# A change to a kernel

A Trainium2 kernel in Tile. Each change is traced through the code before it is run; then its result is given, and at the end why.

## The inputs

From the reference program:

~~~python
D_MODEL = 1024
BATCH = 1
SEQ = 512
DEPTH = 1
D_RNN = 1280
RNN_BLOCKS = 10
RNN_BW = D_RNN // RNN_BLOCKS
CONV_W = 4
LRU_C = 8.0
N_HEADS = 8
HEAD_DIM = 128
D_ATT = N_HEADS * HEAD_DIM
KV_RANK = 256
IDX_HEADS = 8
IDX_DIM = 64
TOPK_MAX = 256
Q_BLOCK = 128
IDX_SCALE = IDX_DIM ** -0.5 * IDX_HEADS ** -0.5
ATT_SCALE = HEAD_DIM ** -0.5
N_GROUPS = 4
EXP_PER_GROUP = 8
N_EXPERTS = N_GROUPS * EXP_PER_GROUP
TOP_K_INNER = 2
D_EXPERT = 512
MOE_BLOCK = 128
N_BRANCH = 2
EPS = 1e-6
SPLITS = (D_RNN, D_RNN, D_ATT, KV_RANK, IDX_HEADS * IDX_DIM, IDX_DIM, IDX_HEADS, N_BRANCH * D_MODEL)
D_IN = sum(SPLITS)
DEPTH_2 = 2
GRID_W = 64
NA_HEADS = 8
NA_HEAD_DIM = 64
NA_WIDTH = NA_HEADS * NA_HEAD_DIM
NA_WIN_ROWS = 8
NA_WIN_COLS = 16
NA_COL_BLOCK = NA_WIN_COLS
NA_KEY_COL_BLOCK = 2 * NA_WIN_COLS
DIFF_HEADS = 4
DIFF_HEAD_DIM = 64
DIFF_QK_WIDTH = DIFF_HEADS * 2 * DIFF_HEAD_DIM
DIFF_V_WIDTH = DIFF_HEADS * 2 * DIFF_HEAD_DIM
MLA_HEADS = 8
MLA_NOPE_DIM = 64
MLA_V_DIM = 64
def setup_inputs(seed=0):
    out = dict(first_inputs(seed))
    for name, value in second_inputs(seed + 1).items():
        if name != "x":
            out[name + "_2"] = value
    return out
def setup_inputs(seed=0):
    import zlib
    import numpy as np
    out = dict(_drawn_inputs(seed))
    spreads = {}
    factors = {'b_mod': 3.206,
     'norm1_g': 5.235,
     'conv_b': 6.79,
     'b_rg_a': 8.0,
     'b_rg_x': 8.0,
     'kv_norm_g': 8.0,
     'norm2_g': 7.306,
     'b_group': 7.373,
     'b_expert': 8.0,
     'final_g': 5.48,
     'b_gate_2': 8.0,
     'na_rpb_2': 8.0,
     'diff_lambda_2': 6.224,
     'diff_subln_g_2': 8.0,
     'mla_q_norm_g_2': 8.0,
     'mla_kv_norm_g_2': 8.0,
     'w_mla_qb_2': 5.013,
     'w_mla_kvb_2': 2.988}
    for name, (base, spread) in spreads.items():
        noise = np.random.default_rng([zlib.crc32(name.encode()), seed]).standard_normal(out[name].shape)
        drawn = base * np.exp(spread * noise) if base else spread * noise
        out[name] = __import__('jax').numpy.asarray(drawn.astype(out[name].dtype))
    for name, factor in factors.items():
        out[name] = (out[name] * factor).astype(out[name].dtype)
    return out
~~~

## The kernel

This version passes the check below. Parts that the changes do not touch are left out, as marked.

~~~python
import math
from contextlib import ExitStack
import numpy as np
import concourse.bass as bass
import concourse.tile as tile
from concourse import mybir
from concourse.bass import ds
F32 = mybir.dt.float32
F32R = mybir.dt.float32r
BF16 = mybir.dt.bfloat16
I32 = mybir.dt.int32
AF = mybir.ActivationFunctionType
OP = mybir.AluOpType
AX = mybir.AxisListType.X
PSUM = bass.MemoryType.PSUM
DRAM = bass.MemoryType.DRAM
T = 512
D = 1024
NEG = -1e30
ALPHA = 4.0 ** 0.25
D_FF = 2816
SHIFT = 20.0
# ... lines 23 to 53 left out
def build(ctx, tc, I, out, dbg=None):
    nc = tc.nc
    V, S, G, PE = nc.vector, nc.scalar, nc.gpsimd, nc.tensor
    cp = ctx.enter_context(tc.tile_pool(name="cp", bufs=1))
    sb = ctx.enter_context(tc.tile_pool(name="sb", bufs=1))
    pp = ctx.enter_context(tc.tile_pool(name="pp", bufs=1, space=PSUM))
    dr = ctx.enter_context(tc.tile_pool(name="dr", bufs=1, space=DRAM))
    load = nc.sync.dma_start
    NB = dict(PG=24, PT=6, SG=5, SA=7, LO=4, RAW=3, WH=3, WL=3, SM=24)
    uid = [0]
    def t_(shape, dt, tag, name):
        uid[0] += 1
        return sb.tile(shape, dt, tag=tag, bufs=NB[tag], name=f"{name}_{uid[0]}")
    def pg(name, dt=F32R, shape=(128, 2, 512)):
        return t_(list(shape), dt, "PG", name)
    def pt_(name, dt=F32R, shape=(128, 2, 512)):
        return t_(list(shape), dt, "PT", name)
    def weave(*streams):
        live = [[g, n, 0] for g, n in streams]
        while live:
            s = min(live, key=lambda e: e[2] / e[1])
            s[2] += 1
            try:
                next(s[0])
            except StopIteration:
                live.remove(s)
# ... lines 80 to 94 left out
    def sg(name, w=512, dt=F32):
        return t_([128, w], dt, "SG", name)
    def sa(name, w=512, dt=F32):
        return t_([128, w], dt, "SA", name)
    def sm(name, w, dt=F32):
        return t_([128, w], dt, "SM", name)
    def mmp(name, tag="mm"):
        uid[0] += 1
        return pp.tile([128, 512], F32, tag=tag, bufs=dict(mm=4, tr=3, po=1)[tag], name=f"{name}_{uid[0]}")
    def trp(name):
        return mmp(name, "tr")
    def const(name, shape, dt=F32):
        return cp.tile(list(shape), dt, name=name)
    def f(ap):
        return ap.bitcast(F32)
    def split(hi, lo, src, eng=None):
        S.copy(hi, src)
        (eng or V).tensor_tensor(lo, src, f(hi), OP.subtract)
    def split_sb(hi, lo, src):
        V.tensor_copy(hi, src)
        V.tensor_tensor(lo, src, f(hi), OP.subtract)
# ... lines 116 to 147 left out
    def rsqrt(v, n):
        y = sm("rsy", n)
        S.activation(y, v, AF.Abs_reciprocal_sqrt)
        t = sm("rst", n)
        V.tensor_tensor(t, y, y, OP.mult)
        V.scalar_tensor_tensor(t, t, -0.5, v, OP.mult, OP.mult)
        V.scalar_tensor_tensor(t, t, 1.5, y, OP.add, OP.mult)
        return t
# ... lines 156 to 170 left out
    def bn_part(src, st=None, j=0, k=1):
        if st is None:
            st = sm("bst", 6 * k)
        V.bn_stats(st[:, 6 * j:6 * j + 6], src)
        return st
    def bn_done(st):
        mv = sm("bmv", 2)
        V.bn_aggr(mv, st.rearrange("p (a b) -> p a b", b=6))
        return mv
    def bn(src, n):
        k = -(-n // 512)
        st = None
        for j in range(k):
            st = bn_part(src[:, j * 512:min(n, j * 512 + 512)], st, j, k)
        return bn_done(st)
    def rms_stat(src, n, eps):
        return rms_of(bn(src, n), eps)
    def rms_of(mv, eps):
        v = sm("msq", 1)
        V.scalar_tensor_tensor(v, mv[:, 0:1], mv[:, 0:1], mv[:, 1:2], OP.mult, OP.add)
        V.tensor_scalar(v, v, eps, None, OP.add)
        return rsqrt(v, 1)
    def ln_stat(mv, v):
        r = rsqrt(v, 1)
        nm = sm("bnm", 1)
        V.scalar_tensor_tensor(nm, mv[:, 0:1], -1.0, r, OP.mult, OP.mult)
        return r, nm
    def transposed(tiles, name, evac):
        w = tiles[0].shape[1]
        for k in range(w // 128):
            b = trp(f"{name}{k}")
            for i in range(4):
                PE.transpose(b[:, i * 128:(i + 1) * 128], tiles[i][:, k * 128:(k + 1) * 128], ident)
            evac(k, b)
    def affine_pages(tiles, gcol, bcol, name):
        pages = []
        def ev(k, b):
            s = sg("aff")
            if bcol is None:
                S.activation(s, b, AF.Copy, scale=gcol[:, k:k + 1])
            else:
                S.activation(s, b, AF.Identity, bias=bcol[:, k:k + 1], scale=gcol[:, k:k + 1])
            p = pg(name)
            split_sb(p[:, 0], p[:, 1], s)
            pages.append(p)
        transposed(tiles, name, ev)
        return pages
    def groups(kt, g):
        n = -(-kt // g)
        base, r = divmod(kt, n)
        o, k = [], 0
        for i in range(n):
            w = base + (1 if i < r else 0)
            o.append((k, w))
            k += w
        return o
    def mm3(ps, l, r, start, stop):
        mmk(ps, [(l, r)], start, stop)
    def mmk(ps, pairs, start, stop):
        for n, (l, r) in enumerate(pairs):
            PE.matmul(ps, l[0], r[1], start=start and n == 0, stop=False)
            PE.matmul(ps, l[1], r[0], start=False, stop=False)
        for n, (l, r) in enumerate(pairs):
            PE.matmul(ps, l[0], r[0], start=False, stop=stop and n == len(pairs) - 1)
    def stacked_k(src, name, view=lambda t: t):
        p = pg(name)
        for m in range(2):
            own, other = slice(64 * m, 64 * m + 64), slice(64 - 64 * m, 128 - 64 * m)
            S.copy(view(p[own, m]), src[own])
            V.tensor_tensor(view(p[other, m]), src[own], f(view(p[own, m])), OP.subtract)
        return p
    def stacked_q(src, name):
        p = pg(name)
        lo = t_([128, 2, 512], F32R, "LO", name)
        for m in range(2):
            own, other = slice(64 * m, 64 * m + 64), slice(64 - 64 * m, 128 - 64 * m)
            S.copy(p[own, m], src[own])
            V.tensor_tensor(lo[own, m], src[own], f(p[own, m]), OP.subtract)
            G.tensor_copy(lo[other, m], f(lo[own, m]))
            G.tensor_copy(p[other, m], f(p[own, m]))
        return p, lo
    def mm_stacked(ps, q, k, m, cols):
        PE.matmul(ps, q[1][:, m, cols], k, start=True, stop=False)
        PE.matmul(ps, q[0][:, m, cols], k, start=False, stop=True)
    class FM:
        def __init__(self, W, xs, base, end, eng=None):
            self.eng = eng
            self.W, self.xs, self.base, self.end = W, xs, base, end
            self.kgs = groups(len(xs), 8)
            self.cur = -1
        def fetch(self, c0):
            gi = (c0 - self.base) // 256
            if gi != self.cur:
# ... lines 264 to 268 left out
                for k0, g in self.kgs:
                    r = t_([128, g, gw], F32, "RAW", "raw")
                    load(r, self.W[k0 * 128:(k0 + g) * 128, g0:g0 + gw].rearrange("(k p) n -> p k n", p=128))
                    self.raws.append(r)
            return c0 - self.g0
        def early(self, cols, name="fm"):
            o = []
            for fm, c0 in cols:
                o0 = fm.fetch(c0)
                hi = t_([128, 8, 128], F32R, "WH", "wh")
                lo = t_([128, 8, 128], F32R, "WL", "wl")
                split(hi, lo, fm.raws[0][:, :, o0:o0 + 128], fm.eng)
                o.append((mmp(name), hi, lo))
            for tk in (slice(0, 256), slice(256, 512)):
                for ps, hi, lo in o:
                    mmk(ps[:, tk], [((hi[:, k], lo[:, k]), (x[:, 0, tk], x[:, 1, tk])) for k, x in enumerate(self.xs)], True, True)
            return [ps for ps, _, _ in o]
        def tile(self, c0, w=128, name="fm"):
            o = self.fetch(c0)
            ps = mmp(name)
            kt = len(self.xs)
            for (k0, g), raw in zip(self.kgs, self.raws):
                hi = t_([128, g, w], F32R, "WH", "wh")
                lo = t_([128, g, w], F32R, "WL", "wl")
                split(hi, lo, raw[:, :, o:o + w], self.eng)
                xs = self.xs[k0:k0 + g]
                mmk(ps[0:w, :], [((hi[:, k], lo[:, k]), (x[:, 0], x[:, 1])) for k, x in enumerate(xs)],
                    k0 == 0, k0 + g == kt)
            return ps
    class TM:
        def __init__(self, kt, W, c0, n, name="tm", lead=0, tail=0):
            self.kt, self.W, self.c0, self.n, self.name, self.lead, self.tail = kt, W, c0, n, name, lead, tail
            gr = 2048 // n
            raws = [(k, min(gr, kt - k)) for k in range(0, kt, gr)] if n == 512 else groups(kt, gr)
            self.pieces = [(k0, k1, g1) for k0, g in raws for k1, g1 in groups(g, 1024 // n)]
            self.size = dict(raws)
            self.raw = {}
            for p in self.pieces[:lead]:
                self.fetch(p[0])
            self.first = None
        def fetch(self, k0):
            n, g = self.n, self.size[k0]
            if k0 not in self.raw:
                self.raw[k0] = t_([128, g, n], F32, "RAW", "raw")
                load(self.raw[k0], self.W[k0 * 128:(k0 + g) * 128, self.c0:self.c0 + n].rearrange("(k p) n -> p k n", p=128))
            return self.raw[k0]
        def piece(self, p, page=None):
            k0, k1, g1 = p
            raw = self.fetch(k0)
            if page is not None:
                hi, lo = page("wh"), page("wl")
            else:
                hi = t_([128, g1, self.n], F32R, "WH", "wh")
                lo = t_([128, g1, self.n], F32R, "WL", "wl")
            split(hi, lo, raw[:, k1:k1 + g1, :])
            return k0 + k1, g1, hi, lo
        def prepare(self):
            if self.first is None:
                self.first = [self.piece(p) for p in self.pieces[:self.lead]]
            return self
        def run(self, xs, evac, nxt=None):
            n, kt = self.n, self.kt
            pss = [None] * 4
            def products(i, k, g, hi, lo):
                if pss[i] is None:
                    pss[i] = mmp(f"{self.name}{i}")
                tk = slice(i * 128, (i + 1) * 128)
                mmk(pss[i][:, 0:n], [((xs[k + m][:, 0, tk], xs[k + m][:, 1, tk]), (hi[:, m], lo[:, m])) for m in range(g)],
                    k == 0, k + g == kt)
            end = len(self.pieces) - self.tail
            self.prepare()
            if self.lead:
                for i in range(4):
# ... lines 342 to 357 left out
    def dense_tm_g(xs, W, c0, n, evac, name="tm", **k):
        yield from TM(len(xs), W, c0, n, name, **k).run(xs, evac)
    def lagging(gen, later, lag=1):
        for _ in gen:
            while len(later) > lag:
                later.pop(0)()
        while later:
            later.pop(0)()
    def dense_tm(*a, **k):
        for _ in dense_tm_g(*a, **k):
            pass
# ... lines 369 to 391 left out
    PLAN = [(1, 1, 1, 1), (0, 0, 0, 0), (1, 1, 0, 0), (1, 1, 1, 1)]
    def mod_weights(j):
        raws = []
        k0 = 0
        while k0 < 8:
            big = PLAN[j][k0 // 2]
            g = 4 if big else 2
            raw = t_([128, g, 2, 256], F32, "RAW" if big else "PT", "raw")
            for t in range(2):
                load(raw[:, :, t], w_mod[k0 * 128:(k0 + g) * 128, t * 1024 + j * 256:t * 1024 + (j + 1) * 256]
# ... lines 402 to 405 left out
    def index_weights(j):
        raw = pg("qiw", F32)
        load(raw, w_in[j * 256:(j + 1) * 256, 3840:4352].rearrange("(k p) n -> p k n", p=128))
        return raw
    def modulation(j, raws):
        acc = sa("macc")
        a2 = acc.rearrange("p (t n) -> p t n", t=2)
        for k in range(8):
            src = raws[k]
            if k == 0:
                V.tensor_scalar(a2, src, csil[:, 0:1], None, OP.mult)
            else:
                V.scalar_tensor_tensor(a2, src, csil[:, k:k + 1], a2, OP.mult, OP.add)
        return acc
    def modulated_input(j, acc):
        ps = trp("modc")
        for m in range(4):
            PE.matmul(ps[:, m:m + 1], acc[:, m * 128:(m + 1) * 128], ones[:, 0:1], start=True, stop=True)
        c2 = slice(2 * j, 2 * j + 2)
        V.tensor_tensor(modc[:, c2], ps[:, 0:2], col["b_mod"][:, c2], OP.add)
# ... lines 426 to 437 left out
    def index_queries(j, raw):
        hi = t_([128, 2, 512], F32R, "WH", "wh")
        lo = t_([128, 2, 512], F32R, "WL", "wl")
        split(hi, lo, raw, G)
        for m in range(4):
            cs = slice(m * 128, m * 128 + 128)
            mmk(qps[m], [((hi[:, t, cs], lo[:, t, cs]), (uT[2 * j + t][:, 0], uT[2 * j + t][:, 1])) for t in range(2)],
                j == 0, j == 3)
# ... lines 446 to 461 left out
    def ev_ckv(i, ps):
        r = rms_stat(ps, 256, 1e-6)
        c = sg("chat", 256)
        S.activation(c, ps, AF.Copy, scale=r)
        chat.append(c)
# ... lines 467 to 469 left out
    ps = fm.tile(4352, 72)
# ... lines 471 to 504 left out
    def top_k(r0, r1):
        for r in range(r0, r1):
            for i in range(1, 4):
                m8 = sm("m8", 8)
                V.max(m8, sel[i])
                V.match_replace(sel[i], m8, sel[i], -3e38)
                yield
        if r1 == 16:
            for i in range(1, 4):
                V.tensor_scalar(sel[i], sel[i], -1e38, NEG, OP.is_gt, OP.mult)
# ... lines 515 to 541 left out
    gate_d = dr.tile([16, 128, 512], F32, name="gate_d")
    gT = []
    def gate(d):
        pga = fma.tile(4424 + 128 * d)
        th = sg("ga")
        S.activation(th, pga, AF.Sigmoid)
        load(gate_d[d], th)
    def rg_first(b, keep):
# ... lines 550 to 555 left out
        ps = fmx.tile(128 * b)
# ... lines 557 to 564 left out
    def rg_gates(b, w2, xc, y, keep):
        wh, wl = w2[:, 0], w2[:, 1]
        pr = trp("rga")
        mm3(pr, (wh[:, 0], wl[:, 0]), (xc[:, 0], xc[:, 1]), True, True)
        pi = trp("rgx")
        mm3(pi, (wh[:, 1], wl[:, 1]), (xc[:, 0], xc[:, 1]), True, True)
        tx = pt_("tx", F32)
        t, gx = tx[:, 0], tx[:, 1]
        S.activation(t, pr, AF.Sigmoid, bias=col["b_rg_a"][:, b:b + 1])
        S.activation(gx, pi, AF.Sigmoid, bias=col["b_rg_x"][:, b:b + 1])
        G.tensor_tensor(gx, gx, y, OP.mult)
        keep.append((b, t, gx))
# ... lines 577 to 595 left out
    def rg_last(b, a, u, gx, y):
# ... lines 597 to 602 left out
        ps = fmg.tile(1280 + 128 * b)
# ... lines 604 to 612 left out
    def rg_lru():
        prev = []
        for g in range(6):
            keep = []
            for n in range(2):
                if g < 5:
# ... lines 619 to 621 left out
                    yield
                if prev:
                    rg_last(*prev[n])
                    yield
                if g < 5:
                    gates()
            if g < 5:
                prev = rg_decay(keep)
                yield
    def chain(*gs):
        for g in gs:
            yield from g
    weave((rg_lru(), 36), (chain(index_scores(), top_k(0, 8)), 50))
    A_d = dr.tile([8, 128, 512], F32, name="A_d")
    fmy = FM(I["w_rnn_out"][0], gT, 0, 1024)
    def branch_a():
        for d in range(8):
            th = sg("ga")
            load(th, gate_d[d])
            pya = fmy.tile(128 * d)
            V.tensor_tensor(th, th, pya, OP.mult)
            load(A_d[d], th)
            yield
    mod_d = dr.tile([4, 1024], F32, name="mod_d")
    def mod_rows(m0, m1):
        for m in range(m0, m1):
# ... lines 648 to 658 left out
            for hf in range(2):
# ... lines 660 to 662 left out
                ps = trp("mrow")
                PE.matmul(ps[0:1, :], ones[:, 0:1], a[:, cs], start=True, stop=True)
                V.tensor_tensor(br[0:1, :], br[0:1, :], ps[0:1, :], OP.add)
                if m == 2:
# ... lines 667 to 679 left out
    P_d = dr.tile([16 * 960], F32, name="P_d")
# ... lines 681 to 685 left out
    E_d = dr.tile([8, 16 * 512 + 64], F32, name="E_d")
# ... lines 687 to 692 left out
    Bd = dr.tile([16, 128, 512], F32, name="Bd")
# ... lines 694 to 698 left out
    for l in range(2):
        lv = sg("lv", 256)
        load(lv, I["diff_lambda_2"][l].rearrange("a b -> (a b)").partition_broadcast(128))
        lp = sg("lp", 128)
        lv4 = lv.rearrange("p (a t b) -> p a t b", a=2, t=2)
# ... lines 704 to 716 left out
    def queries(h):
        ps = fmq.tile(2560 + 128 * h)
        p = pg("qT")
        split(p[:, 0], p[:, 1], ps)
        qT[h] = p
    def gate_b():
        for d in range(10, 16):
            gate(d)
            yield
    att = []
    kv = {}
    def latent_kv(g):
        raw = t_([128, 2, 2, 256], F32, "RAW", "raw")
        for n, nm in enumerate(("w_uk", "w_uv")):
            load(raw[:, n], I[nm][0].rearrange("(k p) h d -> p k (h d)", p=128)[:, :, g * 256:g * 256 + 256])
# ... lines 732 to 735 left out
        for hh in range(2):
            ps = mmp("ak")
            ks = slice(hh * 128, (hh + 1) * 128)
            mmk(ps, [((hi[:, 0, k, ks], lo[:, 0, k, ks]), (cT[k][:, 0], cT[k][:, 1])) for k in range(2)], True, True)
            p = pg("kP")
            split(p[:, 0], p[:, 1], ps)
            kps.append(p)
        for u in range(2):
            ps = mmp("av")
            for m in range(2):
                tk = slice((2 * u + m) * 128, (2 * u + m + 1) * 128)
                mmk(ps[:, m * 256:(m + 1) * 256], [((cT[k][:, 0, tk], cT[k][:, 1, tk]), (hi[:, 1, k], lo[:, 1, k]))
                                                   for k in range(2)], True, True)
            p = pg("vP")
            split(p[:, 0], p[:, 1], ps)
# ... lines 751 to 753 left out
    def att_score(h, i):
# ... lines 755 to 763 left out
        ps = trp("as")
        tk = slice(i * 128, (i + 1) * 128)
        mm3(ps[:, 0:n], (q[:, 0, tk], q[:, 1, tk]), (kP[:, 0, 0:n], kP[:, 1, 0:n]), True, True)
        if i % 2 == 0:
            Pr["bm"] = t_([128, 2, 512], F32, "LO", "bm")
# ... lines 769 to 779 left out
    def att_out(h, j):
        n = 512 - 128 * j
        b = trp("apt")
        for i in range(j, 4):
            PE.transpose(b[:, (i - j) * 128:(i - j + 1) * 128], Pr[h, i][:, j * 128:(j + 1) * 128], ident)
        pt = pt_("pt")
        split(pt[:, 0, 0:n], pt[:, 1, 0:n], b[:, 0:n])
        return lambda: att_products(h, j, pt)
    def att_products(h, j, pt):
        if j == 0:
            Pr["po"] = mmp("ao", "po")
        po, vP = Pr["po"], kv[h // 2][1]
        n = 512 - 128 * j
        hd = slice((h % 2) * 128, (h % 2) * 128 + 128)
        mm3(po[:, j * 128:512], (vP[j][:, 0, hd], vP[j][:, 1, hd]), (pt[:, 0, 0:n], pt[:, 1, 0:n]), j == 0, j == 3)
        if j == 3:
            p = pg("att")
            split(p[:, 0], p[:, 1], po)
            att.append(p)
    weave((pipelined(8, att_score, att_out), 36), (gate_b(), 6), (mod_rows(1, 4), 13))
    fmb = FM(I["w_att_out"][0], att, 0, 1024)
    mT = []
    for d in range(8):
        ps = fmb.tile(128 * d)
        a = sg("A")
        load(a, A_d[d])
        v = sg("mv")
        load(v, gate_d[8 + d])
        V.tensor_tensor(v, v, ps, OP.mult)
        G.tensor_tensor(v, v, a, OP.add)
        p = pg("mT")
        hi, lo = (p[:, n].rearrange("p (c r) -> p r c", r=8) for n in range(2))
        split(hi, lo, v.rearrange("p (r c) -> p r c", r=8))
        mT.append(p)
    def row(name, src):
        t = pg(name, F32, (128, 1024))
        load(t, src.partition_broadcast(128))
        return t
    g1R = row("g1R", mod_d[0])
    carved = [None, 1024]
    def carve(name, shape, dt=F32):
        n = int(np.prod(shape[1:]))
        if carved[1] + n > 1024:
            carved[0], carved[1] = carve_pages.pop(0), 0
        a = carved[0][:, carved[1]:carved[1] + n]
        carved[1] += n
        if len(shape) == 3:
            a = a.rearrange("p (a b) -> p a b", b=shape[2])
        elif len(shape) == 4:
            a = a.rearrange("p (a b c) -> p a b c", b=shape[2], c=shape[3])
        return a if dt == F32 else a.bitcast(dt)
    carve_pages = [pg("carve", F32, (128, 1024))]
    for p in carve_pages:
        G.memset(p[:, 0:1], 0.0)
    h1, h1t = [], []
    xv = I["x"][0].rearrange("(r c) d -> c r d", r=8)
    for i in range(4):
        x = t_([128, 2, 512], F32, "LO", "h1")
        h1t.append(x.rearrange("p t n -> p (t n)"))
        x = [x[:, hf] for hf in range(2)]
        for hf in range(2):
# ... lines 841 to 851 left out
    V.memset(oneb, 1.0)
    sh2R = row("sh2R", mod_d[1])
    sc2R = row("sc2R", mod_d[2])
    u2_d = dr.tile([512, 1024], F32, name="u2_d")
    wge = t_([128, 8, 36], F32, "SG", "wge")
# ... lines 857 to 869 left out
        def ev(i, ps):
            t = sg("mixt")
            V.tensor_tensor(t, ps, g1R[:, cs], OP.mult)
            V.tensor_tensor(h1[i][hf], h1[i][hf], t, OP.add)
            sts[i] = bn_part(h1[i][hf], sts.get(i), hf, 2)
            if hf == 0:
                hss[i] = pt_("u2", F32, (128, 1024))
            G.tensor_tensor(hss[i][:, cs], h1[i][hf], sc2R[:, cs], OP.mult)
            if hf:
                modulated(i)
        return ev
    def modulated(i):
        r = rms_of(bn_done(sts[i]), 1e-6)
        u = hss[i]
        for hf in range(2):
            cs = slice(hf * 512, hf * 512 + 512)
            V.scalar_tensor_tensor(u[:, cs], u[:, cs], r, sh2R[:, cs], OP.mult, OP.add)
        later.append(lambda: logits(i, u))
    def logits(i, u):
# ... lines 889 to 891 left out
        for q in range(2):
# ... lines 893 to 897 left out
            for k in range(4):
                cs = slice(k * 128, k * 128 + 128)
                ks.append(((wgh[:, 4 * q + k], wgl[:, 4 * q + k]), (p[:, 0, cs], p[:, 1, cs])))
        mmk(lg[0:36, i * 128:(i + 1) * 128], ks, True, True)
    for hf in range(2):
        lagging(dense_tm_g(mT, I["w_out"][0], hf * 512, 512, ev_mix(hf), "mix", tail=3 * hf), later, 2)
# ... lines 904 to 912 left out
    def bc(ap, n):
        return ap.unsqueeze(2).to_broadcast([128, 4, n])
    def br(ap, n):
        return ap.unsqueeze(1).to_broadcast([128, 4, n])
    def first_max(vals, n, name, oh):
        mx = carve(name + "m", [128, 4])
        V.tensor_reduce(mx, vals, AX, OP.max)
        V.tensor_tensor(oh, vals, bc(mx, n), OP.is_equal)
        V.tensor_tensor(oh, oh, br(rio[:, 0:n], n), OP.mult)
        ix = carve(name + "i", [128, 4])
        V.tensor_reduce(ix, oh, AX, OP.max)
        V.tensor_tensor(oh, oh, bc(ix, n), OP.is_equal)
        return mx
# ... lines 926 to 957 left out
    CAP = 64
    slot_tiles = [(const(f"tok{n}", [128, w], I32), const(f"ids{n}", [128, w], I32), const(f"gts{n}", [128, w]))
                  for n, w in enumerate((16, 32))]
    def halves(dst, src, paired):
        if not paired:
            return [(dst, src)]
        s2 = src.rearrange("p (j t) -> p t j", t=2)
        return [(dst[0:CAP], s2[0:CAP, 0]), (dst[CAP:128], s2[CAP:128, 1])]
    def slots(tiles, base, paired):
        tok, ids, gt = tiles
# ... lines 968 to 971 left out
        R = pt_("R", F32R, (128, 8, 128))
        n = CAP if paired else 128
        for o in range(0, 128, n):
            V.tensor_tensor(R[:, :, o:o + n], iota[:, 0:n].unsqueeze(1).to_broadcast([128, 8, n]),
# ... lines 976 to 986 left out
        def gates():
            ps = trp("slotg")
            for m in range(8):
                PE.matmul(ps[:, 0:64], R[:, m], payg[:, m // 2, m % 2], start=m == 0, stop=m == 7)
            a = sg("sg", 64)
            V.tensor_copy(a, ps[:, 0:64])
            V.tensor_tensor(a[:, 0:32], a[:, 0:32], a[:, 32:64], OP.add)
            for d, s in halves(gt, a[:, 0:32], paired):
                V.tensor_copy(d, s)
        return tok, ids, gt, gates
    tok0, ids0, gt0, gates0 = slots(slot_tiles[0], 0, True)
    ge = carve("ge", [128, 4, 4])
    V.tensor_tensor(ge, gl, bc(gm, 4), OP.subtract)
    S.activation(ge, ge, AF.Sigmoid, bias=shiftc)
    gw = carve("gw", [128, 4])
    V.tensor_reduce(gw, ge, AX, OP.add)
    gt = carve("gt", [128, 4, 4])
    V.tensor_tensor(gt, ge, goh, OP.mult)
    gs = carve("gs", [128, 4])
    V.tensor_reduce(gs, gt, AX, OP.add)
    V.reciprocal(gw, gw)
    V.tensor_tensor(gw, gw, gs, OP.mult)
    gate = carve("gate", [128, 4, 2])
    ex = carve("ex", [128, 4])
    V.tensor_tensor(ex, m1, m2, OP.subtract)
    for j in range(2):
        S.activation(gate[:, :, j], ex, AF.Sigmoid, scale=1.0 - 2 * j)
        V.tensor_tensor(gate[:, :, j], gate[:, :, j], gw, OP.mult)
    gth = const("gth", [128, 4, 2], F32R)
    gtl = const("gtl", [128, 4, 2], F32R)
    split_sb(gth, gtl, gate)
    for j in range(2):
        for n, val in enumerate((gth, gtl)):
            V.tensor_tensor(payg[:, :, j, 32 * n:32 * n + 32], oh[:, :, j], bc(f(val)[:, :, j], 32), OP.mult)
    gates0()
    def normalizer(gcol, bcol, gvec, bvec, dst):
        gR = row("lng", gvec)
        bR = row("lnb", bvec)
        pages = []
        def norm(i, v, mv, var, later=None):
            r, nm = ln_stat(mv, var)
            if gcol is None:
                eng = V if i == 3 else G
                for cs in (slice(0, 512), slice(512, 1024)):
                    S.activation(v[:, cs], v[:, cs], AF.Identity, bias=nm, scale=r)
                    eng.tensor_tensor(v[:, cs], v[:, cs], gR[:, cs], OP.mult)
                    eng.tensor_tensor(v[:, cs], v[:, cs], bR[:, cs], OP.add)
                    load(dst(i)[:, :, cs], v[:, cs])
                return
            S.activation(v, v, AF.Identity, bias=nm, scale=r)
            if later is None:
                turn(i, v)
            else:
                later.append(lambda: turn(i, v))
        def turn(i, v):
            if not pages:
                pages.extend(pg("xT") for _ in range(8))
            tk = slice(i * 128, (i + 1) * 128)
            for q in range(2):
                b = trp("xt")
                s = sg("xs")
                for k in range(4):
                    PE.transpose(b[:, k * 128:(k + 1) * 128], v[:, (4 * q + k) * 128:(4 * q + k + 1) * 128], ident)
                for k in range(4):
                    kk, c = 4 * q + k, slice(k * 128, k * 128 + 128)
                    S.activation(s[:, c], b[:, c], AF.Identity, bias=bcol[:, kk:kk + 1], scale=gcol[:, kk:kk + 1])
                    split(pages[kk][:, 0, tk], pages[kk][:, 1, tk], s[:, c])
            G.tensor_tensor(v, v, gR, OP.mult)
            G.tensor_tensor(v, v, bR, OP.add)
            load(dst(i), v)
        return norm, pages
    def with_eps(mv, eps):
        v = sm("bvr", 1)
        V.tensor_scalar(v, mv[:, 1:2], eps, None, OP.add)
        return v
    def rows_of(t):
        return lambda i: t[i * 128:(i + 1) * 128, :]
    NG = 2
    xgs = [pg("xg", F32, (128, 1024)) for _ in range(NG)]
    for x in xgs:
        G.memset(x, 0.0)
    def gather(tokc, xg):
        G.indirect_dma_start(out=xg, out_offset=None, in_=u2_d[:, :],
                             in_offset=bass.IndirectOffsetOnAxis(ap=tokc, axis=0), bounds_check=511, oob_is_err=False)
    def hidden(p1, p3):
        hd = sg("hid")
        S.activation(hd, p1, AF.Tanh, scale=0.5)
        V.scalar_tensor_tensor(hd, hd, 1.0, p1, OP.add, OP.mult)
        V.scalar_tensor_tensor(hd, hd, 0.5, p3, OP.mult, OP.mult)
        return hd
    def token_rows(tok, out):
        V.tensor_copy(out[:, 0], tok)
        for i in range(1, 4):
            V.tensor_scalar(out[:, i], out[:, 0], -128.0 * i, None, OP.add)
    def outputs(py, gtc, rows):
        place = sa("place", 512, F32R)
        V.tensor_tensor(place.rearrange("p (i n) -> p i n", n=128), iota[:, 0:128].unsqueeze(1).to_broadcast([128, 4, 128]),
                        rows.unsqueeze(2).to_broadcast([128, 4, 128]), OP.is_equal)
        y = pt_("y", F32, (128, 1024))
        yh = pt_("yh", F32R, (128, 1024))
        yl = pt_("yl", F32R, (128, 1024))
        for m in range(2):
            cs = slice(m * 512, m * 512 + 512)
            V.scalar_tensor_tensor(y[:, cs], py[m], gtc, g2R[:, cs], OP.mult, OP.mult)
            split(yh[:, cs], yl[:, cs], y[:, cs])
        def combine():
            for i in range(4):
                for m in range(2):
                    cs = slice(m * 512, m * 512 + 512)
                    ps = trp("cmb")
                    pl = place[:, i * 128:(i + 1) * 128]
                    PE.matmul(ps, pl, yl[:, cs], start=True, stop=False)
                    PE.matmul(ps, pl, yh[:, cs], start=False, stop=True)
                    V.tensor_tensor(h1[i][m], h1[i][m], ps, OP.add)
                    yield
        return combine()
    def tokens(tokc, xg):
        gather(tokc, xg)
        xh = pt_("xh", F32R, (128, 8, 128))
        xl = pt_("xl", F32R, (128, 8, 128))
        for q in range(2):
            b = trp("xgt")
            for k in range(4):
                PE.transpose(b[:, k * 128:(k + 1) * 128], xg[:, (4 * q + k) * 128:(4 * q + k + 1) * 128], ident)
            split(xh[:, 4 * q:4 * q + 4], xl[:, 4 * q:4 * q + 4], b.rearrange("p (k n) -> p k n", n=128))
        return xh, xl
    def expert_in(W1, W3, xh, xl):
        pss = []
        for W in (W1, W3):
            ps = mmp("e1")
            for q in range(4):
                raw = t_([128, 2, 512], F32, "RAW", "w13")
                load(raw, W[q * 256:(q + 1) * 256, :].rearrange("(k p) n -> p k n", p=128))
                hi = t_([128, 2, 512], F32R, "WH", "wh")
                lo = t_([128, 2, 512], F32R, "WL", "wl")
                split(hi, lo, raw)
                mmk(ps, [((xh[:, 2 * q + k], xl[:, 2 * q + k]), (hi[:, k], lo[:, k])) for k in range(2)],
                    q == 0, q == 3)
            pss.append(ps)
        return hidden(*pss)
    def expert_out(hd, W2):
        b = trp("hdt")
        for k in range(4):
            PE.transpose(b[:, k * 128:(k + 1) * 128], hd[:, k * 128:(k + 1) * 128], ident)
        hp = pt_("hp")
        split(hp[:, 0], hp[:, 1], b)
        py = [mmp("e2") for _ in range(2)]
        for k in range(4):
            raw = t_([128, 1024], F32, "RAW", "w2r")
            load(raw, W2[k * 128:(k + 1) * 128, :])
            hi = t_([128, 1024], F32R, "WH", "wh")
            lo = t_([128, 1024], F32R, "WL", "wl")
            split(hi, lo, raw)
            for m in range(2):
                cs = slice(m * 512, m * 512 + 512)
                ks = slice(k * 128, k * 128 + 128)
                mm3(py[m], (hp[:, 0, ks], hp[:, 1, ks]), (hi[:, cs], lo[:, cs]), k == 0, k == 3)
        return py
    def pair_tokens(j):
        xg = xgs[j % NG]
        gather(tok0[:, j:j + 1], xg)
        xT = pt_("xx", F32, (128, 8, 128))
        cols = xg.rearrange("p (a j) -> p j a", j=8)
        for q in range(2):
            b = trp("xgt")
            for k in range(4):
                PE.transpose(b[:, k * 128:(k + 1) * 128], cols[:, 4 * q + k], ident)
            (V.tensor_copy if q else S.copy)(xT[:, 4 * q:4 * q + 4].rearrange("p k n -> p (k n)"), b)
        return xT
    def both(ps, lhs, rhs, start, stop):
        for h in range(2):
            hs = slice(CAP * h, CAP * h + CAP)
            PE.matmul(ps[hs], lhs[:, hs], rhs[h], start=start, stop=stop)
    def pair_in(j, xT, beside):
        pss = []
        for nm in ("moe_w1", "moe_w3"):
            W = [I[nm][0, 2 * j + h].rearrange("(p a) n -> p a n", a=8) for h in range(2)]
            ps = mmp("e1")
            for q in range(4):
                ws = []
                for h in range(2):
                    raw = t_([128, 2, 512], F32, ("PG", "PG", "WH", "WL")[q], "w13")
                    load(raw, W[h][:, 2 * q:2 * q + 2])
                    ws.append(raw)
                for k in range(2):
                    both(ps, xT[:, 2 * q + k], [w[:, k] for w in ws], q + k == 0, q + k == 4)
                next(beside, None)
            pss.append(ps)
        return hidden(*pss)
    def pair_loads(j):
        W = [I["moe_w2"][0, 2 * j + h].rearrange("(p a) n -> p a n", a=4) for h in range(2)]
        ws = []
        for k in range(4):
            for h in range(2):
                raw = pg("w2r", F32, (128, 1024))
                load(raw, W[h][:, k])
                ws.append(raw)
        return ws
    def pair_out(j, hd, ws):
        b = trp("hdt")
        cols = hd.rearrange("p (a j) -> p j a", j=4)
        for k in range(4):
            PE.transpose(b[:, k * 128:(k + 1) * 128], cols[:, k], ident)
        hp = sg("hp")
        S.copy(hp, b)
        py = [mmp("e2") for _ in range(2)]
        for k in range(4):
            for m in range(2):
                cs = slice(m * 512, m * 512 + 512)
                both(py[m], hp[:, k * 128:k * 128 + 128], [w[:, cs] for w in ws[2 * k:2 * k + 2]], k == 0, k == 3)
        return outputs(py, gt0[:, j:j + 1], rows0[:, :, j])
    def nav_weights(l):
        return TM(8, I["w_in_2"][l], 1024, 512, "nav", lead=3)
    g2R = row("g2R", mod_d[3])
    xres = [dr.tile([512, 1024], F32, name=f"xres{n}") for n in range(4)]
    most = nc.values_load(cnti[0:1, 0:1], min_val=0, max_val=512,
                          skip_runtime_bounds_check_because="a count of at most 512 tokens")
    def more(base):
        with tc.If(most > base):
            tok, ids, gt, gates = slots(slot_tiles[1], base, False)
            gates()
            with tc.For_i(0, 32, 1) as e:
                tk = sm("tkc", 1, I32)
                V.tensor_copy(tk, tok[:, ds(e, 1)])
                gc = sm("gtc", 1)
                V.tensor_copy(gc, gt[:, ds(e, 1)])
                rows = sm("tkr", 4).rearrange("p (i n) -> p i n", n=1)
                token_rows(tk, rows)
                def w(nm):
                    return I[nm][0, ds(e, 1)].rearrange("o k n -> (o k) n")
                hd = expert_in(w("moe_w1"), w("moe_w3"), *tokens(tk, xgs[0]))
                for _ in outputs(expert_out(hd, w("moe_w2")), gc, rows[:, :, 0]):
                    pass
            if base + 128 < T:
                more(base + 128)
    rows0 = const("rows0", [128, 4, 16])
    token_rows(tok0, rows0)
    nav_tm = None
    beside = iter(())
    prev = None
    xs = pair_tokens(0)
    for j in range(17):
        hd = None
        if j < 16:
            hd = pair_in(j, xs, beside)
        if j < 15:
            xs = pair_tokens(j + 1)
        if prev is not None:
            for _ in beside:
                pass
            ws = pair_loads(j - 1)
            if j == 16:
                fgR = row("fgR", I["final_g"])
            beside = pair_out(j - 1, prev, ws)
        prev = hd
    for _ in beside:
        pass
    more(CAP)
    nav_tm = nav_weights(0)
    nav_tm.prepare()
    def softmax_row(ps, scale, dst, n=512):
        mx = sm("mx", 1)
        V.tensor_reduce(mx, ps, AX, OP.max)
        V.tensor_scalar(mx, mx, -scale, -SHIFT, OP.mult, OP.add)
        su = sm("su", 1)
        S.activation(dst, ps, AF.Sigmoid, bias=mx, scale=scale, accum_out=su)
        V.reciprocal(su, su)
        return su
    def p_transposed(Ps, j, name):
        b = trp(name)
        for i in range(4):
            PE.transpose(b[:, i * 128:(i + 1) * 128], Ps[i][:, j * 128:(j + 1) * 128], ident)
        p = pt_("pt")
        split(p[:, 0], p[:, 1], b)
        return p
    def rope_rows(t, sl, half, tab, nh, i0, ni):
        x1 = t[:, :, :, sl:sl + half]
        x2 = t[:, :, :, sl + half:sl + 2 * half]
        cs = tab[:, 0, i0:i0 + ni].unsqueeze(2).to_broadcast([128, ni, nh, half])
        sn = tab[:, 1, i0:i0 + ni].unsqueeze(2).to_broadcast([128, ni, nh, half])
        w = ni * nh * half
        tmp = [sg(f"rp{k}", w).rearrange("p (i h d) -> p i h d", i=ni, h=nh) for k in range(2)]
        V.tensor_tensor(tmp[0], x2, sn, OP.mult)
        V.tensor_tensor(tmp[1], x1, sn, OP.mult)
# ... lines 1271 to 1274 left out
    def layer(l, xT, nav_tm, x_in, x_mid, x_out):
        w_in2 = I["w_in_2"][l]
        m_d = dr.tile([8, 128, 512], F32, name=f"m_d{l}")
        t_d = dr.tile([24, 128, 512], F32, name=f"t_d{l}")
# ... lines 1279 to 1281 left out
        def na_qk(j):
            ps = fq.tile(128 * j)
            naq.append(stacked_q(ps, "naq"))
            ps = fk.tile(512 + 128 * j)
            nak.append(stacked_k(ps.rearrange("p (c r) -> p c r", r=8), "nak", lambda t: t.rearrange("p (r c) -> p c r", c=64)))
        nav = {}
        def ev_nav(i, ps):
            p = pg("nav")
            split(p[:, 0], p[:, 1], ps)
            nav[i * 128] = p
        for _ in nav_tm.run(xT, ev_nav):
            pass
        for o in (64, 192, 320):
# ... lines 1295 to 1300 left out
        def na_score(u, _):
# ... lines 1302 to 1313 left out
            for m in range(2):
                n = 2 * n2 + m
                ks = min(max(16 * n - 8, 0), 32)
                tk = slice(n * 128, n * 128 + 128)
                mm_stacked(ps3[:, m], q, kv[:, :, ks:ks + 32], h % 2, tk)
                off = (16, 8, 8, 0)[n]
                bv = bt.rearrange("p (r c) -> p r c", c=64)[:, :, off:off + 32]
# ... lines 1321 to 1330 left out
            P = sa("naP")
# ... lines 1332 to 1335 left out
        def na_av(u, _):
            b = trp("napt")
            for c in range(4):
                PE.transpose(b[:, c * 128:(c + 1) * 128], nP[u][:, c * 128:(c + 1) * 128], ident)
            pt = pt_("napt")
            split(pt[:, 0], pt[:, 1], b)
            return lambda: na_products(u, pt)
        def na_products(u, pt):
# ... lines 1344 to 1348 left out
            for m in range(2):
                n = 2 * n2 + m
                ks = min(max(16 * n - 8, 0), 32) * 8
                mmk(po[0:64, n * 128:(n + 1) * 128],
                    [((nav[ks + 128 * c][:, 0, hc], nav[ks + 128 * c][:, 1, hc]),
                      (pt[:, 0, (2 * m + c) * 128:(2 * m + c + 1) * 128],
                       pt[:, 1, (2 * m + c) * 128:(2 * m + c + 1) * 128])) for c in range(2)], True, True)
            if n2:
                if h % 2 == 0:
# ... lines 1358 to 1365 left out
        def gate(b, d):
            ps = fgs[b].tile(3744 + 1024 * b + 128 * d)
            th = sg("bg")
            c = l * 24 + b * 8 + d
            S.activation(th, ps, AF.Sigmoid, bias=col["b_gate"][:, c:c + 1])
            return th
        def gates(b, dst, ds_=range(8)):
            for d in ds_:
                load(t_d[dst + d], gate(b, d))
                yield
        def branch(b, xs, src, mT=None):
            fb = FM(I["w_branch_2"][l, b], xs, 0, 1024)
            for d in range(8):
                th = sg("tl")
                load(th, t_d[src + d])
                pb = fb.tile(128 * d)
# ... lines 1382 to 1399 left out
                def ev_df(i, ps, t4=t4):
                    S.copy(t4[i], ps)
# ... lines 1402 to 1405 left out
                def ev_t(k, b, pages=pages, nm=nm):
                    pages.append(stacked_q(b, nm) if nm == "dfq" else stacked_k(b, nm))
# ... lines 1408 to 1410 left out
            def ev_dv(i, ps):
                p = pg("dfv")
                split(p[:, 0], p[:, 1], ps)
                dfv.append(p)
# ... lines 1415 to 1418 left out
        def df_score(h, i):
            q, kk = qk[0][h], qk[1][h]
            tk = slice(i * 128, (i + 1) * 128)
            if i % 2 == 0:
                dP[h, i // 2] = pt_("dfP", F32)
            es = []
            for m in range(2):
                ps = trp("dfs")
                mm_stacked(ps, q, kk[:, m], m, tk)
                e = sa("dfe") if m else dP[h, i // 2][:, i % 2]
                su = softmax_row(ps, 0.125, e)
# ... lines 1430 to 1434 left out
        def df_av(h, j):
            pt = p_transposed([dP[h, i // 2][:, i % 2] for i in range(4)], j, "dfpt")
            return lambda: df_products(h, j, pt)
        def df_products(h, j, pt):
            if j == 0:
                dP["po"] = mmp("dfo", "po")
            po = dP["po"]
            hc = slice(h * 128, h * 128 + 128)
            mm3(po, (dfv[j][:, 0, hc], dfv[j][:, 1, hc]), (pt[:, 0], pt[:, 1]), j == 0, j == 3)
            if j == 3:
                sq = sa("dfsq")
                S.activation(sq, po, AF.Square)
                o = sa("dfoc")
                S.copy(o, po)
                return lambda: df_norm(o, sq)
        def df_norm(o, sq):
            pm = trp("dfm")
            PE.matmul(pm, ones, sq, start=True, stop=True)
            V.tensor_scalar(sq, pm, 1.0 / 128, 1e-6, OP.mult, OP.add)
            y = sa("dfr")
# ... lines 1455 to 1463 left out
        def mla_project_q(filler):
            chat = []
            def ev_cq(i, ps):
                r = rms_stat(ps, 384, 1e-6)
                c = sg("cq", 384)
                S.activation(c, ps, AF.Copy, scale=r)
                chat.append(c)
            yield from dense_tm_g(xT, w_in2, 3072, 384, ev_cq, "mcq")
            next(filler)
            yield
            lat["cqT"] = affine_pages(chat, col["qng"][:, 3 * l:3 * l + 3], None, "cqT")
# ... lines 1475 to 1478 left out
            def ev_ckv(i, ps):
                r = rms_stat(ps[:, 0:256], 256, 1e-6)
                c = sg("ckv", 256)
                S.activation(c, ps[:, 0:256], AF.Copy, scale=r)
                chat2.append(c)
                S.copy(krt[:, i * 32:(i + 1) * 32], ps[:, 256:288])
# ... lines 1485 to 1498 left out
        def mla_kv():
# ... lines 1500 to 1502 left out
            for tt in (1, 0):
                raw = t_([128, 2, 8, 64], F32, "RAW", "raw")
                for k in range(2):
                    load(raw[:, k], wkv[:, k, tt])
# ... lines 1507 to 1509 left out
                for i in range(4):
                    ps = mmp("mkv")
                    tk = slice(i * 128, (i + 1) * 128)
                    for k in range(2):
                        if tt:
                            mm3(ps, (ckT[k][:, 0, tk], ckT[k][:, 1, tk]), (hi[:, k], lo[:, k]), k == 0, k == 1)
                        else:
                            mm3(ps, (hi[:, k, tk], lo[:, k, tk]), (ckT[k][:, 0], ckT[k][:, 1]), k == 0, k == 1)
                    if tt:
                        p = pg("mv", shape=(128, 8, 2, 64))
# ... lines 1520 to 1526 left out
        def mla_q(hg):
            qbs = [pg("qb", F32, (128, 2, 384)) for _ in range(2)]
            qb = [qbs[i // 2][:, i % 2] for i in range(4)]
            def ev_qb(i, ps):
                S.copy(qb[i], ps)
            yield from dense_tm_g(lat["cqT"], I["w_mla_qb_2"][l], hg * 384, 384, ev_qb, "qb")
            for i in range(2):
                rope_rows(qbs[i].rearrange("p i (h d) -> p i h d", d=96), 64, 16, rope16, 4, 2 * i, 2)
            lat["qb", hg] = qb
            yield
        mla_out = []
        mP = {}
        def mla_qk(h):
            krP, kf4, qb = lat["krP"], lat["kf"], lat["qb", h // 4]
            b = trp("qbt")
            for j in range(4):
                PE.transpose(b[0:96, j * 128:(j + 1) * 128], qb[j][:, (h % 4) * 96:(h % 4 + 1) * 96], ident)
            q = pt_("mq")
            split(q[0:96, 0], q[0:96, 1], b[0:96])
            kk = pt_("mk")
            load(f(kk[0:64]), f(kf4[h // 2][64 * (h % 2):64 * (h % 2) + 64]))
            load(f(kk[64:96]), f(krP[64:96]))
            mP["qk", h] = q, kk
        def mla_score(h, i):
# ... lines 1551 to 1554 left out
            q, kk = mP["qk", h]
            tk = slice(i * 128, (i + 1) * 128)
            ps = mmp("ms")
            mm3(ps, (q[0:96, 0, tk], q[0:96, 1, tk]), (kk[0:96, 0], kk[0:96, 1]), True, True)
            if i % 2 == 0:
                mP["e"] = t_([128, 2, 512], F32, "LO", "me")
# ... lines 1561 to 1567 left out
        def mla_av(h, j):
            pt = p_transposed([mP[h, i] for i in range(4)], j, "mpt")
            return lambda: mla_products(h, j, pt)
        def mla_products(h, j, pt):
# ... lines 1572 to 1574 left out
            def small():
                PE.matmul(po[0:64], mv[j][:, h, 0], pt[:, 1], start=False, stop=False)
            if j:
                small()
# ... lines 1579 to 1603 left out
        def residual(xs, W, src, name, norm, nxt=None):
# ... lines 1605 to 1611 left out
                def ev(i, ps, cs=cs, hf=hf):
                    v = vs[i]
                    V.scalar_tensor_tensor(v[:, cs], v[:, cs], ALPHA, ps, OP.mult, OP.add)
                    sts[i] = bn_part(v[:, cs], sts.get(i), hf, 2)
                    if hf:
                        mv = bn_done(sts[i])
                        norm(i, v, mv, with_eps(mv, 1e-5), later)
# ... lines 1619 to 1627 left out
        for j in range(22):
            pgt = first.pop(0) if j < 2 else fgt.tile(128 * j)
# ... lines 1630 to 1632 left out
            pup = first.pop(0) if j < 1 else fup.tile(D_FF + 128 * j)
# ... lines 1634 to 1638 left out
        if l == 0:
            return xT, residual(hid, I["w_ffn_out_2"][l], x_mid, "ffo", norm, nxt=lambda: nav_weights(1))
        residual(hid, I["w_ffn_out_2"][l], x_mid, "ffo", norm)
    lat0 = {}
    norm, xT = normalizer(col["ln_in_g"], col["ln_in_b"], I["ln_in_g_2"], I["ln_in_b_2"], rows_of(xres[0]))
    for i in range(4):
# ... lines 1645 to 1647 left out
        S.activation(sq, a, AF.Square, accum_out=ms)
        V.tensor_tensor(a, a, fgR, OP.mult)
        mv = bn(a, 1024)
        v = sm("msq", 1)
        V.tensor_scalar(v, ms, 1e-5 / 1024, 1e-11, OP.mult, OP.add)
        V.tensor_tensor(v, v, mv[:, 1:2], OP.add)
        norm(i, a, mv, v)
    xT, nav_tm = layer(0, xT, nav_tm, xres[0], xres[1], rows_of(xres[2]))
    o4 = out.rearrange("o (r c) d -> c (o r) d", r=8)
    layer(1, xT, nav_tm, xres[2], xres[3], lambda i: o4[16 * i:16 * i + 16])
_NAMES = ['x', 'c', 'w_mod', 'b_mod', 'norm1_g', 'w_in', 'conv_w', 'conv_b', 'w_rg_a', 'b_rg_a', 'w_rg_x', 'b_rg_x',
          'lru_lambda', 'kv_norm_g', 'w_uk', 'w_uv', 'w_rnn_out', 'w_att_out', 'w_out', 'norm2_g', 'w_group', 'b_group',
          'w_expert', 'b_expert', 'moe_w1', 'moe_w3', 'moe_w2', 'final_g', 'ln_in_g_2', 'ln_in_b_2', 'w_in_2', 'b_gate_2',
          'na_rpb_2', 'diff_lambda_2', 'diff_subln_g_2', 'mla_q_norm_g_2', 'mla_kv_norm_g_2', 'w_mla_qb_2',
          'w_mla_kvb_2', 'w_branch_2', 'w_out_2', 'ln1_g_2', 'ln1_b_2', 'w_ffn_in_2', 'w_ffn_out_2', 'ln2_g_2', 'ln2_b_2']
def kernel(**inputs):
    import concourse.bacc as _bacc
    from concourse.bass_utils import run_bass_kernel_spmd as _run
    nc = _bacc.Bacc("TRN2", target_bir_lowering=False, num_devices=1, dynamic_dma_scratch_size=4096)
    arrays, aps = {}, {}
    def add(key, a):
        a = np.ascontiguousarray(a)
        arrays[f"in_{key}_dram"] = a
        aps[key] = nc.dram_tensor(f"in_{key}_dram", a.shape, mybir.dt.from_np(a.dtype), kind="ExternalInput").ap()
# ... lines 1672 to 1675 left out
    out = nc.dram_tensor("out_0_dram", (1, T, D), F32, kind="ExternalOutput").ap()
# ... lines 1677 to 1681 left out
~~~

## The check

Each version is built for the chip and then run in the instruction-level simulator with its race detector on. The run must end, and the outputs must be finite and agree with the reference within bounds. A version can fail by a data race, a semaphore race, a deadlock, NaN or inf, wrong values, a read of memory that it has not written, or a refusal by the build. The simulator fills memory that was never written with NaN and refuses most reads of bytes that still belong to an earlier tile. Tile gives a tile its slot at its first write; tiles of one tag take their slots in the order in which the code first writes them, while other ready work may be reordered; a deadlock over slots is found when the kernel is built.

## Change 1, to the kernel above

~~~diff
--- before.py
+++ after.py
@@ -811,9 +811,11 @@
         hi, lo = (p[:, n].rearrange("p (c r) -> p r c", r=8) for n in range(2))
         split(hi, lo, v.rearrange("p (r c) -> p r c", r=8))
         mT.append(p)
-    def row(name, src):
+    def row(name, src, pinned=False):
         t = pg(name, F32, (128, 1024))
-        load(t, src.partition_broadcast(128))
+        ins = load(t, src.partition_broadcast(128))
+        if pinned:
+            tc.keep_in_program_order(ins)
         return t
     g1R = row("g1R", mod_d[0])
     carved = [None, 1024]
@@ -1020,8 +1022,8 @@
             V.tensor_tensor(payg[:, :, j, 32 * n:32 * n + 32], oh[:, :, j], bc(f(val)[:, :, j], 32), OP.mult)
     gates0()
     def normalizer(gcol, bcol, gvec, bvec, dst):
-        gR = row("lng", gvec)
-        bR = row("lnb", bvec)
+        gR = row("lng", gvec, True)
+        bR = row("lnb", bvec, True)
         pages = []
         def norm(i, v, mv, var, later=None):
             r, nm = ln_stat(mv, var)
@@ -1115,7 +1117,7 @@
         for W in (W1, W3):
             ps = mmp("e1")
             for q in range(4):
-                raw = t_([128, 2, 512], F32, "RAW", "w13")
+                raw = pg("w13", F32)
                 load(raw, W[q * 256:(q + 1) * 256, :].rearrange("(k p) n -> p k n", p=128))
                 hi = t_([128, 2, 512], F32R, "WH", "wh")
                 lo = t_([128, 2, 512], F32R, "WL", "wl")
@@ -1132,7 +1134,7 @@
         split(hp[:, 0], hp[:, 1], b)
         py = [mmp("e2") for _ in range(2)]
         for k in range(4):
-            raw = t_([128, 1024], F32, "RAW", "w2r")
+            raw = pg("w2r", F32, (128, 1024))
             load(raw, W2[k * 128:(k + 1) * 128, :])
             hi = t_([128, 1024], F32R, "WH", "wh")
             lo = t_([128, 1024], F32R, "WL", "wl")
@@ -1237,13 +1239,13 @@
             ws = pair_loads(j - 1)
             if j == 16:
                 fgR = row("fgR", I["final_g"])
+                nav_tm = nav_weights(0)
+                more(CAP)
             beside = pair_out(j - 1, prev, ws)
         prev = hd
+    nav_tm.prepare()
     for _ in beside:
         pass
-    more(CAP)
-    nav_tm = nav_weights(0)
-    nav_tm.prepare()
     def softmax_row(ps, scale, dst, n=512):
         mx = sm("mx", 1)
         V.tensor_reduce(mx, ps, AX, OP.max)
~~~

### Trace

1. The diff, hunk by hunk.
- `row`: gains `pinned`; the load is passed to `tc.keep_in_program_order`. Touches sync-queue DMAs into PG tiles.
- `normalizer`: `gR` and `bR` are pinned; two PG tiles of [128, 1024] per call.
- `expert_in`: `raw` moves from RAW to PG, with the same shape [128, 2, 512] F32.
- `expert_out`: `raw` moves from RAW to PG, [128, 1024] F32.
- Main loop: `nav_weights(0)` and `more(CAP)` move into trip j == 16, before `pair_out(15, ...)`. `nav_tm.prepare()` moves ahead of the last drain of `beside`. Touches RAW, WH, WL, PG, SG, SA, PT, SM, mm, tr, `h1`, `xgs[0]`.

2. Shapes of the moved tiles. `pg("w13", F32)` takes the default (128, 2, 512), 4 KiB per partition, the size of the existing PG pages. `w2r` is 1024 × 4 = 4096 bytes. The PG slot size is unchanged. RAW still holds [128, 4, 512] tiles from `TM.fetch`, so it does not shrink or grow. The load destinations are F32 from F32 sources on the sync queue, so no cast arises.

3. What is live when `more(CAP)` is now traced. At j = 16, `hd = None` and no `pair_in` runs. `for _ in beside: pass` drains the combine of pair 14. Then come `ws = pair_loads(15)` (8 PG tiles), `fgR`, `nav_weights(0)` and `more(CAP)`. The If block is scheduled as a unit, so each tile scheduled to be written before it and read after it holds its slot throughout. `prev` (the `hid` of pair 15) is read by `pair_out` after the block and is such a tile.

4. RAW. `TM(8, ..., 512, "nav", lead=3)` gives `gr = 4` and raws (0,4), (4,4). The pieces are (0,0,2), (0,2,2), (4,0,2), (4,2,2). `pieces[:3]` fetches k0 = 0 and k0 = 4, so 2 of 3 RAW slots are held across the If until `prepare` and `run` read them. Does the If body still ask for RAW? `expert_in` and `expert_out` now use `pg`; `tokens`, `hidden` and `outputs` use PT, SG and SA. No printed line in the body takes RAW, so this suspicion closes. Lines 968-971 and 976-986 of `slots` are left out.

5. PG across the If. The printed tiles held across it are:
- `ws`: 8
- `fgR`: 1
- `g2R`: 1, read in `outputs` both inside and after
- `xgs[0]`: 1, used in the body
- `carve_pages`: at most 1, if `slots` still reads carved data

`xgs[1]` is last read in `pair_tokens(15)`. `g1R`, `sh2R`, `sc2R` and `mT` end in the mix phase. That is about 12 of 24. Inside one loop trip, 8 `w13` and 4 `w2r` tiles are written, each released after its `split`. Even all 12 at once would fit in the 12 free slots, and rotation needs only one. There is no PG cycle here.

6. Order of PG first writes before the If. The `w2r` loads of pair 15 need 8 slots and `fgR` one. Their slots come from PG tiles of earlier trips, such as the `w13` tiles of pair 15, whose readers are traced in trip j = 15 or before. None of those readers lies behind the If, so the loads complete without it.

7. SG (5 slots). `prev` holds one. In the If, `gates()` takes `a = sg("sg", 64)` and frees it after the `halves` copy. Each trip takes `hd = sg("hid")` and frees it after the transposes in `expert_out`. The peak is 2 or 3 with the unseen part of `slots`. `wge` was read only in the logits phase. `hp = sg("hp")` of pair 15 comes after the block. Five slots cover this.

8. PT (6), SA (7), WH and WL (3 each). The `y`, `yh`, `yl` and `place` of pair 14 are fully consumed by the drain before the If. In the passing version the same drain preceded `more`, and pair 15's were also finished. `xT` of pair 15 ends in `pair_in(15)`. So the body starts with PT as free as before. `prepare()` is traced after the If, so WH and WL are not held across it.

9. `prepare()` before the last drain. It writes 3 `hi` in WH and 3 `lo` in WL, all slots, held until `nav_tm.run`. Does anything between need WH or WL? `combine` uses only `trp("cmb")`, `place`, `yl`, `yh` and `h1`. `pair_out` takes its weights from `ws` in PG. The earlier WH/WL users, `w13` with q = 2, 3 in `pair_in(15)` and the If's `hi`/`lo`, are released by matmuls traced earlier. The splits add Scalar copies and Vector subtracts between `outputs` and the combine adds, and they read RAW bytes loaded in step 4 under the same `self.raw[k0]`.

10. PSUM. The `e1` banks of pair 15 are read by `hidden` in trip 15. `py` of pair 14 is read in `outputs`, which runs eagerly inside `pair_out`. No mm or tr tile is open across the If. Inside it the sequence is unchanged: two `e1`, then two `e2`, 4 of 4 at most. `pair_out(15)` opens its groups after the block with `start` at `k == 0`.

11. Values. The If body adds overflow tokens into `h1[i][m]`, and pair 15's combine now adds after it instead of before. Only the order of fp32 additions changes. The body gathers into `xgs[0]`; its last main-loop use was `pair_tokens(14)`, and pair 15 used `xgs[1]`. `gt0` and `rows0` come from `slot_tiles[0]` and a const, while `more` writes `slot_tiles[1]`. `pair_out(15)` therefore reads the same `prev`, `ws`, `gt0[:, 15:16]` and `rows0[:, :, 15]` as before. `most` is loaded from `cnti` earlier than both positions.

12. Pinned rows. The Trainium skill does not say what `keep_in_program_order` does beyond its name. Taken as an ordering edge on the sync queue, could a pinned load wait for a slot that only later-traced work frees? At the first `normalizer` call, PG holds little more than `fgR`, since `ws` and `g2R` are freed by `pair_out(15)`. Holding a load at its traced position shortens the life of its tile rather than lengthening it. The later calls in `layer` are left out, so their PG counts cannot be formed. The readers `G.tensor_tensor(v, v, gR, ...)` follow the load by a tracked read-after-write.

13. Weighing. No printed line leads to a race, an unwritten read or a slot cycle. The riskiest new access is the set of tiles held across `tc.If`: two RAW tiles, eight new PG tiles and `prev`. The lines `raw = pg("w13", F32)` and `raw = pg("w2r", F32, (128, 1024))` take the body off RAW, and the PG count of step 5 leaves room. The remaining risk is a slot deadlock at build from tiles in omitted lines or from the pinned loads. The version is expected to pass.

Verdict before the run: it passes the check (chance of passing: 72 in 100).

### Result

The version deadlocked.

~~~text
DeadlockException: Deadlock detected!
Tile raw_2154_9905 (needed by I-9906, InstDMACopy from kernel.py::271) is waiting for a slot of tag 'RAW' of pool 'sb' (bufs=3); all of that tag's slots are held by raw_1781_8301, raw_1782_8303, raw_2148_9864.
Tile rb_1783_8306 (needed by I-8305, BassTileConditionalBlock from kernel.py::1207) is waiting for a slot of tag 'SG' of pool 'sb' (bufs=5); only 1 of that tag's slots is held (by hid_1747_8195), but this control-flow block can't start until as many are free as its body uses.
If the tiles on a line above must be live at the same time, raise bufs= for their tag or give some of them another tag.
  line 1679, in kernel: with tile.TileContext(nc) as tc, ExitStack() as ctx:
~~~

## Trying a fix

The If block's entry, the line for `rb_1783_8306`, wants more than the four free SG slots: all 5. The fifth, `hid_1747_8195`, is pair 15's `prev`, freed only by the transposes in `pair_out(15)`, which the moved `more(CAP)` now precedes. `prepare` follows the block, so nav's two RAW tiles stay held and `raw_2154_9905` waits too. Step 7 counted a peak; the block likely counts body tiles up to `bufs`. By that count PG has the same slip: 12 tiles at each of four nested levels exceed 24, while `ws`, `fgR` and `g2R` are held. Nothing held across the block that its body does not use may sit in a tag its body fills. RAW has one slot beside nav's two, for the pair's `hid`; PT is already filled by the body and empty beforehand, so it suits the weights.

~~~diff
--- before.py
+++ after.py
@@ -1071,6 +1071,7 @@
         G.indirect_dma_start(out=xg, out_offset=None, in_=u2_d[:, :],
                              in_offset=bass.IndirectOffsetOnAxis(ap=tokc, axis=0), bounds_check=511, oob_is_err=False)
-    def hidden(p1, p3):
-        hd = sg("hid")
+    def hidden(p1, p3, hd=None):
+        if hd is None:
+            hd = sg("hid")
         S.activation(hd, p1, AF.Tanh, scale=0.5)
         V.scalar_tensor_tensor(hd, hd, 1.0, p1, OP.add, OP.mult)
@@ -1118,5 +1119,5 @@
             ps = mmp("e1")
             for q in range(4):
-                raw = pg("w13", F32)
+                raw = pt_("w13", F32)
                 load(raw, W[q * 256:(q + 1) * 256, :].rearrange("(k p) n -> p k n", p=128))
                 hi = t_([128, 2, 512], F32R, "WH", "wh")
@@ -1135,5 +1136,5 @@
         py = [mmp("e2") for _ in range(2)]
         for k in range(4):
-            raw = pg("w2r", F32, (128, 1024))
+            raw = pt_("w2r", F32, (128, 1024))
             load(raw, W2[k * 128:(k + 1) * 128, :])
             hi = t_([128, 1024], F32R, "WH", "wh")
@@ -1175,5 +1176,5 @@
                 next(beside, None)
             pss.append(ps)
-        return hidden(*pss)
+        return hidden(*pss, t_([128, 512], F32, "RAW", "hid"))
     def pair_loads(j):
         W = [I["moe_w2"][0, 2 * j + h].rearrange("(p a) n -> p a n", a=4) for h in range(2)]
~~~

With `hid` in RAW, no printed SG tile lives across the block. RAW holds `hid` and two nav tiles, exactly 3, and the printed body asks for none. In PT the loop already wrote six tiles; `xh`, `xl` and one rotating weight need three at once, and slot sizes do not grow. All PT tiles of earlier pairs end before the block. The risk is a RAW or PG tile in the left-out lines of `slots`, or the pinned loads; passing is likelier. Chance of passing: 80 in 100.

The patched version passed the check.

The pass confirms that the block can stand ahead of `pair_out(15)` once `hid` is off SG. It does not separate the two moves: `hid` to RAW and the weights to PT ran together, so the PG count stays untested. The patch cures the fault and adds no ordering line. It gives up the change's two `pg` lines in the body and a RAW slot for `hid`. The patched version was not run on a chip.

## Why change 1 failed

The deciding rule comes from the message: a conditional block "can't start until as many are free as its body uses". A body whose peak step 7 put at 2 or 3 was refused with 4 free, so the count is likely of its tiles, nested blocks included, capped at `bufs`. The waiting tile `rb_1783_8306` comes from a left-out line of `slots`, so the body's full SG count cannot be formed from the printed lines. Before the change, `more(CAP)` followed the last `pair_out` and drain, when no `hid` was live.

On a chip. The build stops while the instructions are being ordered, so no program exists and nothing reaches a chip.

The trace in hindsight. Step 7 went wrong. It found the culprit, "`prev` holds one", then closed with "The peak is 2 or 3 ... Five slots cover this", assuming that slots rotate inside the block as outside. Step 3 had noted that the block "is scheduled as a unit", but applied this only to held tiles, not to what the body needs at entry. No step followed the recursion `more(base + 128)`, which puts four levels (bases 64, 192, 320, 448) in one outer `tc.If`: two printed `sg` tiles each, 8 against 4 free.

Step 5's "rotation needs only one" likely fails by the same count. Its "all 12 at once" covers one of four levels, which together print 48 `pg` tiles, more than the tag's 24. The message does not name PG, and the patched version takes those tiles off it, so no run tested this. Step 13's "No printed line leads to ... a slot cycle" is false. Steps 4 and 9 hold: their RAW, WH and WL counts stand in the patched version, with `hid` in the third RAW slot.

To carry over. When a change moves a `tc.If` between the write and the last read of a tile that its body does not use, list every tag so held across it and compare the free slots with all tiles of that tag first written in the body, nested blocks included and capped at `bufs`, not with the body's peak. This way of counting is inferred from the one refusal; the message says only that as many slots must be free as the body uses.
